# A change to a kernel

A Trainium2 kernel in raw Bass. Each change is traced through the code before it is run; then its result is given, and at the end why.

## The inputs

From the reference program:

~~~python
D_MODEL = 1024
BATCH = 1
SEQ = 512
DEPTH = 2
A_WIDTH = D_MODEL // 2
A_GROUPS = 4
A_GROUP_DIM = A_WIDTH // A_GROUPS
A_CHUNK = 128
HEAD_DIM = 64
B_HEADS = (D_MODEL // 2) // HEAD_DIM
B_KV_HEADS = 2
B_HPG = B_HEADS // B_KV_HEADS
B_WIDTH = B_HEADS * HEAD_DIM
KV_WIDTH = B_KV_HEADS * HEAD_DIM
N_BRANCH = 3
L_CMP = 32
STRIDE_CMP = 16
L_SEL = 64
N_SEL = 16
WINDOW = 256
QBLK = 128
SPLIT_SIZES = (A_WIDTH, A_WIDTH, B_WIDTH, KV_WIDTH, KV_WIDTH, KV_WIDTH, KV_WIDTH, KV_WIDTH, KV_WIDTH, B_HEADS * N_BRANCH)
IN_WIDTH = sum(SPLIT_SIZES)
POOL_WINDOWS = (2, 4, 8, 16)
POOL_GROUPS = 4
POOL_GROUP_DIM = D_MODEL // POOL_GROUPS
N_EXPERT_GROUPS = 4
EXPERTS_PER_GROUP = 8
D_EXPERT = 256
TOP_K_EXPERTS = 2
N_EVEN = (DEPTH + 1) // 2
N_ODD = DEPTH // 2
EPS = 1e-6
NEG_INF = -1e30
FORCE_SCORE = 1e4
kernel_name = 'hybrid_gmlp_nsa_pool_hmoe'
_drawn_inputs = setup_inputs
def setup_inputs(seed: int = 0) -> dict:
    key = jax.random.key(seed)
    keys = iter(jax.random.split(key, 32))
    def nrm(shape, scale):
        return jax.random.normal(next(keys), shape, jnp.float32) * scale
    def gain(shape, noise=0.05):
        return 1.0 + noise * jax.random.normal(next(keys), shape, jnp.float32)
    E, O, L = N_EVEN, N_ODD, DEPTH
    NG, EPG, F = N_EXPERT_GROUPS, EXPERTS_PER_GROUP, D_EXPERT
    return {
        'x': nrm((BATCH, SEQ, D_MODEL), 1.0),
        'mix_norm_even': gain((E, D_MODEL)),
        'w_in': nrm((E, D_MODEL, IN_WIDTH), D_MODEL ** -0.5),
        'a_v_gain': gain((E, A_GROUPS, A_GROUP_DIM)),
        'a_w_s': nrm((E, A_GROUPS, A_CHUNK, A_CHUNK), 0.5 * A_CHUNK ** -0.5),
        'a_b_s': gain((E, A_GROUPS, A_CHUNK), 0.1),
        'q_gain': gain((E, HEAD_DIM)),
        'k_gain': gain((E, N_BRANCH, HEAD_DIM)),
        'cmp_pe': nrm((E, L_CMP, HEAD_DIM), 0.5),
        'w_cmp_k': nrm((E, L_CMP, HEAD_DIM, HEAD_DIM), (L_CMP * HEAD_DIM) ** -0.5),
        'w_cmp_v': nrm((E, L_CMP, HEAD_DIM, HEAD_DIM), (L_CMP * HEAD_DIM) ** -0.5),
        'w_out': nrm((E, D_MODEL, D_MODEL), D_MODEL ** -0.5),
        'mix_norm_odd': gain((O, D_MODEL)),
        'w_pool': nrm((O, POOL_GROUPS, POOL_GROUP_DIM, POOL_GROUP_DIM), POOL_GROUP_DIM ** -0.5),
        'b_pool': nrm((O, POOL_GROUPS, POOL_GROUP_DIM), 0.01),
        'pool_scale': gain((O, D_MODEL), 0.1),
        'ffn_norm': gain((L, D_MODEL)),
        'w_router_group': nrm((L, D_MODEL, NG), D_MODEL ** -0.5),
        'b_router_group': nrm((L, NG), 0.01),
        'w_router_expert': nrm((L, D_MODEL, NG, EPG), D_MODEL ** -0.5),
        'b_router_expert': nrm((L, NG, EPG), 0.01),
        'w_exp_gate': nrm((L, NG, EPG, D_MODEL, F), D_MODEL ** -0.5),
        'w_exp_up': nrm((L, NG, EPG, D_MODEL, F), D_MODEL ** -0.5),
        'w_exp_down': nrm((L, NG, EPG, F, D_MODEL), F ** -0.5),
    }
def setup_inputs(seed=0):
    import zlib
    import numpy as np
    out = dict(_drawn_inputs(seed))
    spreads = {}
    factors = {'a_v_gain': 3.126,
     'k_gain': 3.462,
     'b_pool': 4.148,
     'b_router_group': 3.554,
     'b_router_expert': 2.988}
    for name, (base, spread) in spreads.items():
        noise = np.random.default_rng([zlib.crc32(name.encode()), seed]).standard_normal(out[name].shape)
        drawn = base * np.exp(spread * noise) if base else spread * noise
        out[name] = __import__('jax').numpy.asarray(drawn.astype(out[name].dtype))
    for name, factor in factors.items():
        out[name] = (out[name] * factor).astype(out[name].dtype)
    return out
~~~

## The kernel

This version passes the check below. Parts that the changes do not touch are left out, as marked.

~~~python
import concourse.bass as bass
from concourse import mybir
from contextlib import ExitStack
F32 = mybir.dt.float32
BF16 = mybir.dt.bfloat16
I32 = mybir.dt.int32
ALU = mybir.AluOpType
ACT = mybir.ActivationFunctionType
AX = mybir.AxisListType.X
P = 128
D = 1024
SEQ = 512
NB = SEQ // P
KD = D // P
NEG = -1e30
EPS = 1e-6
HD = 64
# ... lines 18 to 28 left out
def build(nc, t):
    ctx = ExitStack()
    with ctx:
        def sb(name, cols, dt=F32, parts=P):
            return ctx.enter_context(nc.sbuf_tensor(name, [parts, cols], dt))
        def sem(name):
            return ctx.enter_context(nc.semaphore(name))
        def sems(name, n):
            return [sem(f"{name}{i}") for i in range(n)]
        X = sb("x_rows", NB * D)
        NORM = sb("norm", 2 * NB * D)
        TMP = sb("tmp", 6144)
# ... lines 41 to 43 left out
        ident = sb("ident", P)
# ... lines 45 to 64 left out
        gains = sb("gains", 4 * KD)
        r_bias = sb("r_bias", LAYERS * 36)
        w_r = sb("w_r", KD * 36)
        b_s = sb("b_s", 4)
        q_gain = sb("q_gain", 1)
# ... lines 70 to 72 left out
        ssq = sb("ssq", 4 * NB)
        std = sb("std", 4 * NB)
        rstd = sb("rstd", 4 * NB)
        hsq = mix[:, 352:400]
        hstd = mix[:, 400:448]
        hrstd = mix[:, 448:496]
# ... lines 79 to 84 stand in the diff
        csq = mix[:, 704:708]
        early_out = mix[:, 708:712]
        weight = TMP[:, 5888:5896]
# ... lines 88 to 96 left out
        def bank(i):
            return ps[i // 2][:, i % 2, :]
        norm_dram = nc.dram_tensor("norm_rows", [SEQ, D], F32).ap()
        out_dram = nc.dram_tensor("expert_rows", [2 * SEQ, D], F32).ap()
        x3 = X[:, :].rearrange("p (b d) -> p b d", b=NB)
        xs = NORM[:, 0:4096].rearrange("p (b d) -> p b d", b=NB)
        xT = NORM[:, 4096:8192].rearrange("p (k t) -> p k t", k=KD)
        pooled = NORM[:, 4096:8192].rearrange("p (b k t) -> p b k t", b=NB, k=KD)
        YL = NORM[:, :].rearrange("p (k b d) -> p k b d", k=2, b=NB)
        wcmp = NORM[:, 0:4096].rearrange("p (w l e) -> p w l e", w=2, l=32)
        win = [W1[:, i * 4096:(i + 1) * 4096] for i in range(2)]
        kv = W1[:, 8192:11264].rearrange("p (b c) -> p b c", b=NB)
        ws_raw = W1[:, 11264:11776].rearrange("p (g s) -> p g s", g=4)
        wsT = W1[:, 11776:12288].rearrange("p (g t) -> p g t", g=4)
        wout = W1[:, 0:8192].rearrange("p (k n) -> p k n", k=KD)
# ... lines 112 to 133 left out
        xgT = TMP[:, 2048:3072].rearrange("p (k t) -> p k t", k=KD)
# ... lines 135 to 137 left out
        rx = [x.rearrange("p (k t) -> p k t", k=KD) for x in xg]
        dump = TMP[:, 3840:4864]
# ... lines 140 to 148 left out
        gain_v = gains[:, :].rearrange("p (n k) -> p n k", n=4)
        zeros = TMP[:, 0:1024]
        wg_rows = t["w_exp_gate"].rearrange("l g e (p k) f -> (l g e) p (k f)", k=KD)
        wu_rows = t["w_exp_up"].rearrange("l g e (p k) f -> (l g e) p (k f)", k=KD)
        wd_rows = t["w_exp_down"].rearrange("l g e (p j) d -> (l g e) p (j d)", j=2)
        CH = [("q", 1024, 512), ("kc_vc_ks_vs", 1536, 512), ("kw_vw_gates", 2048, 280),
# ... lines 155 to 157 left out
            return 0 if br == 0 else max(0, b - 2)
        def key_blocks(un):
            br, b, _ = un
# ... lines 161 to 166 stand in the diff
        s_wcmp = sem("wcmp_loaded")
        s_ws = sem("ws_loaded")
        s_wout = sem("wout_first_half_loaded")
# ... lines 170 to 173 left out
        s_sq = sem("norm_squares")
        s_ms = sem("norm_mean")
        s_sd = sem("norm_std")
        s_rs = sem("norm_rstd")
        s_xs = sems("norm_rows", NB)
        s_tp = sem("norm_transposed")
        s_ta = sem("norm_evac_act")
        s_tv = sem("norm_evac_dve")
        s_pj = sem("proj_done")
        s_pe_ = sem("proj_evac")
# ... lines 184 to 286 left out
        SMALL = 16 * 14
        MIX_BANK = [0, 2, 4, 6]
        LOGIT_BANK = [6, 0]
        def raw_bank(l, b):
            return (4, 0, 4, 0)[b] if l == 0 else (6, 6, 6, 2)[b]
# ... lines 292 to 298 stand in the diff
            return MAIN * l + i + 1
        def slot_fill(l, i):
            return i // 3 + 1 + (sum(SLOTS[0][k % 3] == SLOTS[1][i % 3] for k in range(MAIN)) if l else 0)
# ... lines 302 to 307 left out
        def x_ready(n, b):
            return [(s_x[b], 16), (s_x1, 2 * (b + 1)), (s_cb, b + 1), (s_x3, b + 1)][n]
# ... lines 310 to 325 left out
        def load_router(eng, l):
            wr = w_r[:, :].rearrange("p (k c) -> p k c", k=KD)
            eng.dma_start(wr[:, :, 0:4], t["w_router_group"][l].rearrange("(p k) g -> p k g", k=KD))\
               .then_inc(s_wr, 16)
            eng.dma_start(wr[:, :, 4:36], t["w_router_expert"][l].rearrange("(p k) g e -> p k (g e)", k=KD))\
# ... lines 331 to 333 left out
        def _(sp):
            gn = [t["mix_norm_even"][0], t["ffn_norm"][0], t["mix_norm_odd"][0], t["ffn_norm"][1]]
            def load_gain(n):
                if n == 2:
# ... lines 338 to 345 stand in the diff
                dst = win[ch % 2][:, 0:KD * n].rearrange("p (k n) -> p k n", k=KD)
                src = t["w_in"][0].rearrange("(p k) n -> p k n", k=KD)[:, :, c0:c0 + n]
                sp.dma_start(dst, src).then_inc(s_w[ch], 16)
            def load_gate_up(l, i, h):
                s = SLOTS[l][i % 3]
                e = l * NE + 2 * i
                c = slice(1024 * h, 1024 * h + 1024)
# ... lines 353 to 366 left out
            def load_down_half(l, i, h):
                s = SLOTS[l][i % 3]
                for a in range(2):
                    e = l * NE + 2 * i + a
                    c = slice(512 * h, 512 * h + 512)
# ... lines 372 to 378 stand in the diff
            rb = r_bias[:, :].rearrange("p (l c) -> p l c", l=LAYERS)
            sp.dma_start(rb[:, :, 0:4], t["b_router_group"].unsqueeze(0).to_broadcast([P, LAYERS, 4])).then_inc(s_small, 16)
            sp.dma_start(rb[:, :, 4:36], t["b_router_expert"].rearrange("l g e -> l (g e)").unsqueeze(0)
                          .to_broadcast([P, LAYERS, 32])).then_inc(s_small, 16)
            sp.dma_start(v_gain, t["a_v_gain"].rearrange("o g d -> o (g d)").to_broadcast([P, 512])).then_inc(s_small, 16)
            sp.dma_start(kc_gain[:, :], t["k_gain"][0, 0:1, :].to_broadcast([P, HD])).then_inc(s_small, 16)
            with nc.allow_non_contiguous_dma(reason="a few columns of small vectors"):
                for h in range(2):
                    r = slice(HD * h, HD * h + HD)
                    sp.dma_start(q_gain[r, :], t["q_gain"].rearrange("o d -> d o")).then_inc(s_small, 16)
                    sp.dma_start(k_gain[r, :], t["k_gain"][0, 1:3, :].rearrange("r d -> d r")).then_inc(s_small, 16)
                sp.dma_start(b_s[:, :], t["a_b_s"][0].rearrange("g t -> t g")).then_inc(s_small, 16)
                for h in range(2):
                    sp.dma_start(pe[HD * h:HD * h + HD, :], t["cmp_pe"][0].rearrange("l d -> d l")).then_inc(s_small, 16)
# ... lines 393 to 398 left out
            sp.dma_start(out_dram.rearrange("(r p) d -> p r d", p=P), zeros.unsqueeze(1).to_broadcast([P, 8, D]))\
              .then_inc(s_zst, 16)
            for ch in range(2, len(CH)):
                sp.wait_ge(s_pj, 4 * (ch - 1))
                load_win(ch)
                if ch == 2:
                    sp.wait_ge(s_tp, 2 * NB)
# ... lines 406 to 410 left out
            for g in range(2):
                rows = t["w_out"][0, 512 + 256 * g:768 + 256 * g, :]
                sp.dma_start(wout[HD * g:HD * g + HD, 4:8, :], rows.rearrange("(i d) n -> d i n", d=HD))\
# ... lines 414 to 416 left out
            for l in range(LAYERS):
                n = 1 + 2 * l
                if l == 0:
# ... lines 420 to 422 left out
                    sp.dma_start(pool_b, t["b_pool"].rearrange("o g e -> o (g e)").to_broadcast([P, D]))\
                      .then_inc(s_poolw, 16)
                    sp.dma_start(pool_sc, t["pool_scale"].to_broadcast([P, D])).then_inc(s_poolw, 16)
                for b in range(NB):
                    if l == 0 and b == NB - 1:
                        sp.wait_ge(s_ps, 2)
                        sp.wait_ge(s_pbs, 1)
# ... lines 430 to 436 stand in the diff
                    load_down(0, 1)
                sp.wait_ge(s_st, 16 * NB * (l + 1))
# ... lines 439 to 492 left out
            for b in range(NB):
                sp.wait_ge(s_cb, NB + b + 1)
                sp.dma_start(t["out"][0, b * P:(b + 1) * P, :], x3[:, b, :]).then_inc(s_out, 16)
            sp.wait_ge(s_out, 16 * NB)
        @block.gpsimd
        def _(pool):
            g = nc.gpsimd
            count = [0]
            def link(ins):
                count[0] += 1
                ins.then_inc(s_gp, 1)
                pool.wait_ge(s_gp, count[0])
# ... lines 505 to 598 left out
            def gain_router(l):
                pool.wait_ge(s_wr, 32 * (l + 1))
                wr = w_r[:, :].rearrange("p (k c) -> p k c", k=KD)
                g.tensor_tensor(wr, wr, gain_v[:, 1 + 2 * l, :].unsqueeze(2).to_broadcast([P, KD, 36]), ALU.mult)\
# ... lines 603 to 616 left out
            for i, w in enumerate((2, 4, 8, 16)):
                for m in (band, band0):
                    select(m[:, i, :], 0.0, 0, [[1, P]], -1)
                    select(m[:, i, :], 0.0, w - 1, [[-1, P]], 1)
                    link(g.tensor_tensor(m[:, i, :], m[:, i, :], ident[:, :], ALU.subtract))
# ... lines 622 to 624 left out
            scale = pool_sc.rearrange("p (g e) -> p g e", g=4)
            for i in range(2):
                wv = w_pool.rearrange("p (g i) e -> p g i e", g=4)[:, :, i, :]
                g.tensor_tensor(wv, wv, scale, ALU.mult).then_inc(s_ps, 1)
            link(g.tensor_tensor(pool_b, pool_b, pool_sc, ALU.mult))
            pool.sem_inc(s_pbs, 1)
# ... lines 631 to 637 stand in the diff
        def _(act):
            a = nc.scalar
            count = [0]
            def link(ins):
                count[0] += 1
                ins.then_inc(s_av, 1)
# ... lines 644 to 667 stand in the diff
                    act.wait_ge(s_pt2, b + 1)
                a.activation(xs[:, b, :], x3[:, b, :], ACT.Copy,
                             scale=rstd[:, n * NB + b:n * NB + b + 1]).then_inc(s_xs[b], 1)
            def raw_out(l, b):
                act.wait_ge(s_rt, NB * l + b + 1)
                a.activation(rx[b % 2][:, 4:8, :], bank(raw_bank(l, b) + 1).rearrange("p (k t) -> p k t", k=4),
                             ACT.Copy).then_inc(s_rxa, 1)
            def pooled_out(b):
                act.wait_ge(s_pt2, b + 1)
                for k in range(4, 8):
                    ins = a.activation(pooled[:, b, k, :], bank(2 * (b % 2) + 1)[:, (k - 4) * P:(k - 3) * P], ACT.Copy,
                                       scale=gain_v[:, 2, k:k + 1])
                ins.then_inc(s_p2a, 1)
            loads = [0]
# ... lines 682 to 714 stand in the diff
                for b in range(NB):
                    proj_tile(ch, b)
            act.wait_ge(s_pe_, 12)
            a.activation(squares.rearrange("p (b c) -> p b c", b=NB), q, ACT.Square).then_inc(s_hs, 1)
            sq2 = squares2.rearrange("p (r b c) -> p r b c", r=2, b=NB)
            a.activation(sq2[:, 0], kv[:, :, 256:384], ACT.Square).then_inc(s_hs, 1)
# ... lines 721 to 726 stand in the diff
            def k_out(r):
                act.wait_ge(s_mt, 7 + r)
# ... lines 729 to 735 stand in the diff
            q_out(0)
            q_out(1)
            q_out(2)
            act.wait_ge(s_mean, 2)
            a.activation(csq[0:HD, 1:2], csq[0:HD, 0:1], ACT.Sqrt).then_inc(s_std, 1)
# ... lines 741 to 746 left out
            a.activation(vstd[:, :], vsq[:, :], ACT.Sqrt).then_inc(s_std, 1)
            a.activation(early_out[:, 0:1], rstd[:, 0:1], ACT.Exp)
            act.wait_ge(s_cs, 1)
            a.activation(scT[:, 0, :], bank(5), ACT.Copy).then_inc(s_csr, 1)
            def exps(n):
# ... lines 752 to 754 left out
                for h in range(2):
                    ins = a.activation(prob[:, n % 2, h, 0:width], bank(2 * (n % 2) + h)[:, 0:width], ACT.Exp,
# ... lines 757 to 759 left out
            def values_out(b):
                act.wait_ge(s_pv, b + 1)
                a.activation(xT[:, 4:8, b * P:(b + 1) * P], bank(6).rearrange("p (i t) -> p i t", i=4), ACT.Copy)\
                 .then_inc(s_ob, 1)
            def cmp_probs_out(j):
                act.wait_ge(s_c4, j + 1)
                a.activation(pcT[:, 4 * j:4 * j + 4, :], bank(5).rearrange("p (j t) -> p j t", j=4), ACT.Copy)\
                 .then_inc(s_c5, 1)
            def v_norm(b):
                act.wait_ge(s_vn, 1)
                for gg in range(4):
                    vv = v[:, b, gg * P:(gg + 1) * P]
                    ins = a.activation(vv, vv, ACT.Copy, scale=vrstd[:, 4 * b + gg:4 * b + gg + 1])
                ins.then_inc(s_vn, 1)
            def gated_out(k):
                act.wait_ge(s_yt, k + 1)
                a.activation(xT[:, k, :], bank(7), ACT.Copy).then_inc(s_yc, 1)
# ... lines 777 to 779 left out
            for n, un in enumerate(UNITS):
                nb = key_blocks(un)
                act.wait_ge(s_pt, n + 1)
                a.activation(pT[:, n % 2, 0:nb], ps[2][:, :, :].rearrange("p c n -> p (c n)")[:, 0:256 * nb]
                             .rearrange("p (a h t) -> p a h t", h=2, t=P), ACT.Copy).then_inc(s_pa, 1)
# ... lines 785 to 788 left out
                if n == 2:
                    act.wait_ge(s_c1, 3)
                    a.activation(sc, sc, ACT.Exp).then_inc(s_c2, 1)
# ... lines 792 to 799 left out
                if n == 9:
                    act.wait_ge(s_pe_, 20)
                    a.activation(u, u, ACT.Gelu).then_inc(s_pe_, 1)
# ... lines 803 to 807 left out
            def route(l):
                act.wait_ge(s_r1, l + 1)
                a.activation(rt["expo"], rt["exin"], ACT.Exp).then_inc(s_r2, 1)
                load_table(ACT.Silu)
            def experts(l):
                n = 1 + 2 * l
                def slots_out():
                    for k in range(4):
                        ins = a.activation(xgT[:, k, :], bank(0)[:, k * P:(k + 1) * P], ACT.Copy,
                                           scale=gain_v[:, n, k:k + 1])
# ... lines 818 to 822 left out
                def rows_out(i):
# ... lines 824 to 828 left out
                    a.activation(ys[i % 2][:, 0:512], bank(4), ACT.Copy).then_inc(s_yr, 1)
                act.wait_ge(s_xp, pair(l, 0))
                slots_out().then_inc(s_xe, 1)
                for i in range(MAIN):
# ... lines 833 to 843 left out
                    if i == 2:
                        act.wait_ge(s_pmt, l + 1)
                        a.activation(pair_mix, bank(6), ACT.Copy).then_inc(s_pmr, 1)
                    if i == OV:
# ... lines 848 to 850 left out
                        with act.Fori(1, OVER_PAIRS + 1) as j:
                            with act.If(n_over + 1 > j):
# ... lines 853 to 860 left out
                                a.activation(ys[0][:, 0:512], bank(4), ACT.Copy).then_inc(v_act[l], 1)
# ... lines 862 to 867 left out
                for h in range(2):
                    act.wait_ge(s_y, pair(l, MAIN - 1)) if h else act.wait_ge(s_lh, l + 1)
                    a.activation(ys[1][:, 512 * h:512 * h + 512], bank(4 + h), ACT.Copy).then_inc(s_ly, 1)
# ... lines 871 to 883 left out
            root(1, 3)
            raw_out(0, 3)
            rows(1, 3)
            load_table(ACT.Exp)
            route(0)
            experts(0)
            for b in range(NB):
                square(2, b, dump)
                root(2, b)
# ... lines 893 to 895 left out
            square(3, 0, dump)
            pooled_out(2)
            root(3, 0)
            rows(3, 0)
            square(3, 1, dump)
            raw_out(1, 0)
            root(3, 1)
            pooled_out(3)
            rows(3, 1)
            square(3, 2, dump)
            raw_out(1, 1)
            root(3, 2)
            rows(3, 2)
            square(3, 3, dump)
            raw_out(1, 2)
            root(3, 3)
            raw_out(1, 3)
            rows(3, 3)
            load_table(ACT.Exp)
# ... lines 915 to 917 left out
        def _(dve):
            ve = nc.vector
            count = [0]
            def link(ins):
                count[0] += 1
                ins.then_inc(s_dv, 1)
                dve.wait_ge(s_dv, count[0])
            def tt(out, in0, in1, op):
# ... lines 926 to 939 stand in the diff
                ve.tensor_scalar(std[:, c], ssq[:, c], 1.0 / D, EPS, ALU.mult, ALU.add).then_inc(s_ms, 1)
            def rroot(n, b):
                dve.wait_ge(s_sd, stat(n, b))
                c = slice(n * NB + b, n * NB + b + 1)
                ve.reciprocal(rstd[:, c], std[:, c]).then_inc(s_rs, 1)
# ... lines 945 to 948 left out
            def mixer_add(b, half):
                dve.wait_ge(s_op, 2 * b + half + 1)
                dst = x3[:, b, half * 512:half * 512 + 512]
                tt(dst, dst, out_bank(b, half), ALU.add).then_inc(s_x1, 1)
            def far_rows(l, b):
                dve.wait_ge(s_yl[b], 32 * (l + 1))
                link(ve.scalar_tensor_tensor(x3[:, b, :], YL[:, 0, b, :], far_weight[:, b:b + 1], x3[:, b, :],
                                             ALU.mult, ALU.add))
                link(ve.scalar_tensor_tensor(x3[:, b, :], YL[:, 1, b, :], far_weight[:, 4 + b:5 + b], x3[:, b, :],
                                             ALU.mult, ALU.add))
            def last_rows(l, b, h):
                dve.wait_ge(s_lm, 8 * l + 2 * b + h + 1)
                dst = x3[:, b, 512 * h:512 * h + 512]
# ... lines 962 to 964 left out
            def pooled_out(b):
                dve.wait_ge(s_pt2, b + 1)
                tt(pooled[:, b, 0:4, :], bank(2 * (b % 2)).rearrange("p (k t) -> p k t", k=4),
                   bc(gain_v[:, 2, 0:4], 2, [P, 4, P]), ALU.mult).then_inc(s_p2v, 1)
            def pool_add(b):
                dve.wait_ge(s_po, b + 1)
# ... lines 971 to 984 stand in the diff
            link(ve.tensor_reduce(hsq[:, 32:48], squares2.rearrange("p (a d) -> p a d", d=HD), AX, ALU.add))
            ve.tensor_scalar(hsq[:, :], hsq[:, :], 1.0 / HD, EPS, ALU.mult, ALU.add).then_inc(s_mean, 1)
            link(ve.tensor_scalar(gate[:, :], gate[:, :], 1.0, None, ALU.add))
            ve.reciprocal(gate[:, :], gate[:, :])
            dve.wait_ge(s_std, 1)
            link(ve.reciprocal(hrstd[:, :], hstd[:, :]))
            qv = q.rearrange("p b (h d) -> p b h d", d=HD)
            hv = hrstd[:, 0:32].rearrange("p (b h) -> p b h", b=NB)
            for b in range(NB):
                tt(qv[:, b], qv[:, b], bc(hv[:, b], 2, [P, NH, HD]), ALU.mult).then_inc(s_qk_n, 1)
            for r in range(2):
                c0 = 256 + 256 * r
                for b in range(NB):
                    kk = kv[:, b, c0:c0 + 128].rearrange("p (g d) -> p g d", g=2)
                    ks = hrstd[:, 32 + 8 * r + 2 * b:34 + 8 * r + 2 * b]
                    ins = tt(kk, kk, bc(ks, 2, [P, 2, HD]), ALU.mult)
                ins.then_inc(s_qk_n, 1)
            dve.wait_ge(s_cz, 2)
            for r in range(2):
# ... lines 1004 to 1006 left out
                for half in range(2):
                    src = rawT[:, r, 16 * half:16 * half + 496].rearrange("p (n j) -> p j n", j=16)
                    ins = tt(cmp_in[r][:, 16 * half:16 * half + 16, 0:31], src,
                             bc(pe[:, 16 * half:16 * half + 16], 2, [P, 16, 31]), ALU.add)
# ... lines 1011 to 1021 left out
            link(ve.tensor_copy(kcn[0:HD, 0:HD], bank(2)[0:HD, 0:HD]))
            link(tt(kcsq[0:HD, :], kcn[0:HD, 0:HD], kcn[0:HD, 0:HD], ALU.mult))
            link(ve.tensor_reduce(csq[0:HD, 0:1], kcsq[0:HD, :], AX, ALU.add))
            ve.tensor_scalar(csq[0:HD, 0:1], csq[0:HD, 0:1], 1.0 / HD, EPS, ALU.mult, ALU.add).then_inc(s_mean, 1)
# ... lines 1026 to 1034 left out
            ve.tensor_copy(kcn[0:HD, HD:2 * HD], kcn[0:HD, 0:HD]).then_inc(s_kn, 1)
# ... lines 1036 to 1040 left out
            ve.tensor_scalar(vsq[:, :], vsq[:, :], 1.0 / P, EPS, ALU.mult, ALU.add).then_inc(s_mean, 1)
# ... lines 1042 to 1051 left out
            def cmp_shift():
                dve.wait_ge(s_c1, 2)
                link(ve.tensor_reduce(cmax[:, :], scf, AX, ALU.max))
                tt(scf, scf, bc(cmax[:, :], 2, [P, NB * NH, 32]), ALU.subtract).then_inc(s_c1, 1)
# ... lines 1056 to 1061 left out
            def cmp_scale():
# ... lines 1063 to 1065 left out
                tt(scf, scf, bc(csum[:, :], 2, [P, NB * NH, 32]), ALU.mult).then_inc(s_c3, 1)
# ... lines 1067 to 1070 left out
            def gated(gg):
                dve.wait_ge(s_pe_, 21)
# ... lines 1073 to 1076 left out
            def gated_out(k):
                dve.wait_ge(s_yt, k + 1)
                ve.tensor_copy(xT[:, k, :], bank(5)).then_inc(s_yv, 1)
# ... lines 1080 to 1105 left out
            ve.reciprocal(vrstd[:, :], vstd[:, :]).then_inc(s_vn, 1)
# ... lines 1107 to 1150 left out
                if n == 30:
                    mixer_add(2, 1)
            def route(l):
# ... lines 1154 to 1160 stand in the diff
                def first_max(src, n, mx, eq, tmp, mi, hot):
                    v3 = lambda ap: ap.rearrange("p (b n) -> p b n", b=NB)
                    link(ve.tensor_reduce(mx, src, AX, ALU.max))
                    link(tt(v3(eq), src, bc(mx, 2, [P, NB, n]), ALU.is_equal))
                    link(ve.scalar_tensor_tensor(v3(tmp), v3(eq), -64.0, bc(col32[:, 0:n], 1, [P, NB, n]),
                                                 ALU.mult, ALU.add))
                    link(ve.tensor_reduce(mi, v3(tmp), AX, ALU.min))
                    link(tt(v3(hot), v3(tmp), bc(mi, 2, [P, NB, n]), ALU.is_equal))
                first_max(lgt[:, :, 0:4], 4, rt["gmax"], rt["eq4"], rt["t4"], rt["gmin"], rt["ghot"])
                tt(rt["exin"][:, 0:16].rearrange("p (b n) -> p b n", b=NB), lgt[:, :, 0:4],
                   bc(rt["gmax"], 2, [P, NB, 4]), ALU.subtract)
# ... lines 1172 to 1174 left out
                link(tt(prod, le, bc(ghot, 3, [P, NB, 4, 8]), ALU.mult))
# ... lines 1176 to 1183 left out
                for c, h in enumerate((rt["h1"], rt["h2"])):
                    ins = tt(O[:, c], bc(h.rearrange("p (b e) -> p b e", b=NB), 2, [P, NB, 4, 8]),
                             bc(ghot, 3, [P, NB, 4, 8]), ALU.mult)
# ... lines 1187 to 1193 left out
                link(ve.reciprocal(weight[:, 0:4], rt["p1"]))
# ... lines 1195 to 1309 left out
            rroot(1, 3)
# ... lines 1311 to 1315 left out
            for b in range(1, NB):
                far_rows(0, b)
                mean(2, b - 1)
                last_rows(0, b, 0)
                rroot(2, b - 1)
# ... lines 1321 to 1323 left out
            mean(2, 3)
            rroot(2, 3)
            pool_add(0)
            pooled_out(2)
            mean(3, 0)
            rroot(3, 0)
            pool_add(1)
            raw_out(1, 0)
            mean(3, 1)
            pooled_out(3)
            rroot(3, 1)
            pool_add(2)
            raw_out(1, 1)
            mean(3, 2)
            rroot(3, 2)
            pool_add(3)
            raw_out(1, 2)
            mean(3, 3)
            raw_out(1, 3)
            rroot(3, 3)
# ... lines 1344 to 1347 left out
                for h in range(2):
                    last_rows(1, b, h)
        @block.tensor
# ... lines 1351 to 1368 stand in the diff
            def raw_rows(l, b):
                pe_.wait_ge(*x_ready(1 + 2 * l, b))
                if l and b == 0:
                    pe_.wait_ge(s_cb, NB)
                xv = x3[:, b, :].rearrange("p (c k) -> p k c", k=KD)
                for k in range(KD):
                    ins = te.transpose(bank(raw_bank(l, b) + k // 4)[:, (k % 4) * P:(k % 4 + 1) * P], xv[:, k, :],
                                       ident[:, :])
                ins.then_inc(s_rt, 1)
            def logits(l, b):
                wr = w_r[:, :].rearrange("p (k c) -> p k c", k=KD)
# ... lines 1380 to 1382 left out
                for k in range(KD):
                    ins = mm(bank(LOGIT_BANK[l])[:, b * 36:(b + 1) * 36], rx[b % 2][:, k, :], wr[:, k, :],
# ... lines 1385 to 1393 stand in the diff
                i = 4 * ch + b
                if b == 0:
# ... lines 1396 to 1402 stand in the diff
            def transpose_blocks(o, src, c0):
# ... lines 1404 to 1410 stand in the diff
            transpose_blocks(bank(0), kv, 0)
            transpose_blocks(bank(1), kv, P)
            project(3, 0)
            project(3, 1)
# ... lines 1415 to 1422 left out
            for l in range(32):
                for w in range(2):
                    for g in range(2):
                        r = slice(64 * g, 64 * g + 64)
                        o = 64 * w + 32 * g
                        ins = mm(bank(2)[o:o + 32, 0:HD], cmp_in[w][r, l, :], wcmp[r, w, l, :],
                                 start=(l == 0), stop=(l == 31), tile_position=(64 * g, o))
            ins.then_inc(s_cm, 1)
            project(3, 2)
# ... lines 1432 to 1434 left out
            transpose_blocks(bank(1), kv, 256)
            pe_.wait_ge(s_mta, 3)
            transpose_blocks(bank(3), kv, 512)
            project(3, 3)
            pe_.wait_ge(s_kn, 1)
            pe_.wait_ge(s_vb, 1)
            te.transpose(bank(2)[:, 0:64], kcn[0:64, :], ident[0:64, 0:64]).then_inc(s_kt, 1)
            def gate_rows(b, k0, k1):
                w = win[0].rearrange("p (k n) -> p k n", k=KD)
                if k0 == 0:
                    pe_.wait_ge(s_w[4], 16)
                    pe_.wait_ge(s_pe_, 16 + b)
                for k in range(k0, k1):
                    ins = mm(bank(7), xT[:, k, b * P:(b + 1) * P], w[:, k, :], start=(k == 0), stop=(k == KD - 1))
                if k1 == KD:
# ... lines 1450 to 1461 left out
            def cmp_scores():
                pe_.wait_ge(s_kv, 1)
                pe_.wait_ge(s_pe_, 16)
# ... lines 1465 to 1493 left out
            def spatial(gg):
                if gg == 0:
                    pe_.wait_ge(s_wsm, 1)
                    pe_.wait_ge(s_vg, NB)
                    pe_.wait_ge(s_pe_, 20)
# ... lines 1499 to 1528 left out
            def between(n):
# ... lines 1530 to 1537 left out
                if n == 9:
                    pe_.wait_ge(s_pe_, 20)
# ... lines 1540 to 1628 left out
            def experts(l):
                def slots_in(x):
                    xv = x.rearrange("p (c k) -> p k c", k=KD)
# ... lines 1632 to 1692 left out
                with pe_.Fori(1, OVER_PAIRS + 1) as j:
                    with pe_.If(n_over + 1 > j):
# ... lines 1695 to 1699 left out
                        gate_up(w, range(KD)).then_inc(v_pe[l], 1)
# ... lines 1701 to 1729 left out
                        pe_.wait_ge(s_ly, 2 * l + h + 1)
                        mm(bank(MIX_BANK[b] + h), pair_mix[:, b * P:(b + 1) * P], ys[1][:, 512 * h:512 * h + 512],
                           start=True, stop=True).then_inc(s_lm, 1)
# ... lines 1733 to 1739 stand in the diff
                for c in range(KD):
                    g, i = c // 2, c % 2
                    xv = xs[:, :, g * 256:(g + 1) * 256].rearrange("p b (c i) -> p b i c", i=2)[:, :, i, :]
                    o = bank(2 * (b % 2) + c // 4)[:, (c % 4) * P:(c % 4 + 1) * P]
                    ins = mm(o, xv[:, b, :], (band0 if b == 0 else band)[:, g, :], start=True, stop=(b == 0))
                    if b:
                        ins = mm(o[:, 0:16], xv[:, b - 1, :], spill[:, g, :], start=False, stop=True)
# ... lines 1747 to 1780 left out
_INS = ['x', 'mix_norm_even', 'w_in', 'a_v_gain', 'a_w_s', 'a_b_s', 'q_gain', 'k_gain', 'cmp_pe', 'w_cmp_k',
# ... lines 1782 to 1799 left out
~~~

## The check

Each version is built for the chip and then run in the instruction-level simulator with its race detector on. The run must end, and the outputs must be finite and agree with the reference within bounds. A version can fail by a data race, a semaphore race, a deadlock, NaN or inf, wrong values, a read of memory that it has not written, or a refusal by the build. The simulator fills memory that was never written with NaN and refuses most reads of bytes that still belong to an earlier tile. The race detector takes semaphore waits and drains, with what follows from them, as order. Queue order serves between TensorE's matmuls and transposes, except in the row-tile case below; on another engine it does not order a compute instruction's write after an earlier compute instruction's read, whatever the distance. It also counts as data races, when nothing orders them, two engines on one PSUM bank and 32-partition quadrant, reads included; two matmuls from different row tiles of one tiling mode into one bank and quadrant; and two Pool instructions in which different Q7 cores both read or both write the same 16 partitions, the cores being counted from each operand's start partition. A wait on an engine's compute instruction covers its earlier compute instructions. Most reads of SBUF or PSUM bytes last written under another tensor's name are refused, padding included.

## Change 1, to the kernel above

~~~diff
--- before.py
+++ after.py
@@ -79,6 +79,7 @@
         vsq = mix[:, 496:512]
         vstd = mix[:, 512:528]
         vrstd = mix[:, 528:544]
+        minus_rstd = vrstd[:, 0:NB]
         gate = mix[:, 544:640]
         cmax = mix[:, 640:672]
         csum = mix[:, 672:704]
@@ -161,6 +162,7 @@
             return b + 1 - first_key(br, b)
         s_x = sems("x_loaded", NB)
         s_w = sems("win_loaded", len(CH))
+        s_w0b = sem("first_win_second_half_loaded")
         s_gain = sem("first_gain_loaded")
         s_small = sem("small_loaded")
         s_wr = sem("router_loaded")
@@ -292,7 +294,7 @@
         def out_bank(b, half):
             return bank(7) if b < NB - 1 else bank(2 + half)
         def stat(n, b):
-            return 1 + NB * (n - 1) + b + 1 if n else 1
+            return NB * n + b + 1
         HALVED = (3, 4, 14, 15)
         OV = 9
         def pair(l, i):
@@ -338,8 +340,9 @@
                     return sp.dma_start(gain_v[:, n, :].rearrange("p (g i) -> p g i", g=4),
                                         gn[n].rearrange("(g p i) -> p g i", g=4, i=2))
                 return sp.dma_start(gain_v[:, n, :], gn[n].rearrange("(p k) -> p k", k=KD))
-            for b in range(NB):
+            def load_x(b):
                 sp.dma_start(x3[:, b, :], t["x"][0, b * P:(b + 1) * P, :]).then_inc(s_x[b], 16)
+            load_x(0)
             load_gain(0).then_inc(s_gain, 16)
             def load_win(ch):
                 _, c0, n = CH[ch]
@@ -372,7 +375,13 @@
                     sp.dma_start(dn[s][:, a, :].rearrange("p (j d) -> p j d", j=2)[:, :, c],
                                  t["w_exp_down"].rearrange("l g e (p j) d -> (l g e) p j d", j=2)[e, :, :, c])\
                       .then_inc(s_last if h else s_dnl[s], 16)
-            load_win(0)
+            w_first = t["w_in"][0].rearrange("(p k) n -> p k n", k=KD)
+            for h in range(2):
+                ks = slice(4 * h, 4 * h + 4)
+                sp.dma_start(win[0].rearrange("p (k n) -> p k n", k=KD)[:, ks, :],
+                             w_first[:, ks, CH[0][1]:CH[0][1] + 512]).then_inc(s_w0b if h else s_w[0], 16)
+            for b in range(1, NB):
+                load_x(b)
             load_win(1)
             for n in (1, 2, 3):
                 load_gain(n).then_inc(s_small, 16)
@@ -430,7 +439,7 @@
                         load_down(0, 2)
                         sp.wait_ge(s_op, 2 * NB)
                         load_gate_up(0, 1, 0)
-                    sp.wait_ge(s_xs[b], n + 1)
+                    sp.wait_ge(s_xs[b], n)
                     sp.dma_start(norm_dram[b * P:(b + 1) * P, :], xs[:, b, :]).then_inc(s_st, 16)
                 if l == 0:
                     load_gate_up(0, 1, 1)
@@ -631,7 +640,7 @@
             pool.wait_ge(s_zst, 16)
             experts(0)
             for b in range(NB):
-                pool.wait_ge(s_xs[b], 3)
+                pool.wait_ge(s_xs[b], 2)
                 g.tensor_tensor(x3[:, b, :], x3[:, b, :], pool_b, ALU.add).then_inc(s_pb, 1)
             experts(1)
         @block.scalar
@@ -644,24 +653,16 @@
                 act.wait_ge(s_av, count[0])
             def square(n, b, o):
                 act.wait_ge(*x_ready(n, b))
-                if n:
+                if n or b:
                     act.wait_ge(s_sq, NB * n + b)
                 a.activation(o, x3[:, b, :], ACT.Square,
                              accum_out=ssq[:, n * NB + b:n * NB + b + 1]).then_inc(s_sq, 1)
-            def norm0():
-                for b in range(NB):
-                    square(0, b, xs[:, b, :])
-                act.wait_ge(s_ms, 1)
-                a.activation(std[:, 0:NB], std[:, 0:NB], ACT.Sqrt).then_inc(s_sd, 1)
-                act.wait_ge(s_rs, 1)
-                for b in (0, 2):
-                    a.activation(xs[:, b, :], x3[:, b, :], ACT.Copy, scale=rstd[:, b:b + 1]).then_inc(s_xs[b], 1)
             def root(n, b):
                 act.wait_ge(s_ms, stat(n, b))
                 c = slice(n * NB + b, n * NB + b + 1)
                 a.activation(std[:, c], std[:, c], ACT.Sqrt).then_inc(s_sd, 1)
             def rows(n, b):
-                act.wait_ge(s_rs, stat(n, b))
+                act.wait_ge(s_rs, stat(n, b) + 1)
                 if n == 3 and b < NB - 1:
                     act.wait_ge(s_pt2, b + 2)
                 if n == 3:
@@ -682,33 +683,39 @@
             def load_table(f):
                 a.activation(table_out[:, loads[0]:loads[0] + 1], rstd[:, 0:1], f)
                 loads[0] += 1
-            def norm_evac(n):
-                for b in range(NB):
-                    act.wait_ge(s_tp, 2 * b + 2)
-                    for k in range(4):
-                        ins = a.activation(xT[:, 4 + k, b * P:(b + 1) * P],
-                                           bank(2 * (b % 2) + 1)[:, k * P:(k + 1) * P], ACT.Copy,
-                                           scale=gain_v[:, n, 4 + k:5 + k])
-                    ins.then_inc(s_ta, 1)
-            norm0()
+            def x_out(b):
+                act.wait_ge(s_tp, 2 * b + 2)
+                for k in range(4):
+                    ins = a.activation(xT[:, 4 + k, b * P:(b + 1) * P], bank(2 * (b % 2) + 1)[:, k * P:(k + 1) * P], ACT.Copy,
+                                       scale=gain_v[:, 0, 4 + k:5 + k])
+                ins.then_inc(s_ta, 1)
             act.wait_ge(s_gain, 16)
-            norm_evac(0)
+            x_out(0)
+            square(0, 0, dump)
+            root(0, 0)
+            for b in range(1, NB):
+                x_out(b)
+                square(0, b, dump)
+                root(0, b)
             act.wait_ge(s_small, SMALL)
-            link(a.activation(q_gain[:, :], q_gain[:, :], ACT.Copy, scale=HD ** -0.5))
             def proj_tile(ch, b):
                 i = 4 * ch + b
                 act.wait_ge(s_pj, i + 1)
                 src = bank(4 + i % 4)
+                own = rstd[:, b:b + 1]
                 if ch == 0:
+                    act.wait_ge(s_rs, stat(0, b))
                     a.activation(q[:, b, :].rearrange("p (i g d) -> p g i d", i=4, g=2),
-                                 src.rearrange("p (g i d) -> p g i d", g=2, i=4), ACT.Copy).then_inc(s_pe_, 1)
+                                 src.rearrange("p (g i d) -> p g i d", g=2, i=4), ACT.Copy, scale=own).then_inc(s_pe_, 1)
                 elif ch == 1:
-                    a.activation(kv[:, b, 0:512], src, ACT.Copy).then_inc(s_pe_, 1)
+                    a.activation(kv[:, b, 0:512], src, ACT.Copy, scale=own).then_inc(s_pe_, 1)
                 elif ch == 2:
-                    a.activation(kv[:, b, 512:768], src[:, 0:256], ACT.Copy)
-                    a.activation(gate[:, b * 24:(b + 1) * 24], src[:, 256:280], ACT.Exp, scale=-1.0).then_inc(s_pe_, 1)
+                    act.wait_ge(s_rs, stat(0, NB - 1) + 1)
+                    a.activation(kv[:, b, 512:768], src[:, 0:256], ACT.Copy, scale=own)
+                    a.activation(gate[:, b * 24:(b + 1) * 24], src[:, 256:280], ACT.Exp,
+                                 scale=minus_rstd[:, b:b + 1]).then_inc(s_pe_, 1)
                 else:
-                    a.activation(v[:, b, :], src, ACT.Gelu).then_inc(s_pe_, 1)
+                    a.activation(v[:, b, :], src, ACT.Gelu, scale=own).then_inc(s_pe_, 1)
                     act.wait_ge(s_pe_, i + 1)
                     a.activation(v_squares[:, b, :], v[:, b, :], ACT.Square).then_inc(s_vs, 1)
             for ch in range(3):
@@ -721,6 +728,8 @@
             a.activation(sq2[:, 1], kv[:, :, 512:640], ACT.Square).then_inc(s_hs, 1)
             act.wait_ge(s_mean, 1)
             a.activation(hstd[:, :], hsq[:, :], ACT.Sqrt).then_inc(s_std, 1)
+            act.wait_ge(s_small, SMALL)
+            link(a.activation(q_gain[:, :], q_gain[:, :], ACT.Copy, scale=HD ** -0.5))
             def q_out(i):
                 act.wait_ge(s_mt, 3 + i)
                 a.activation(qT[:, i, :], bank((0, 1, 3, 0)[i]), ACT.Copy, scale=q_gain[:, 0:1]).then_inc(s_mta, 1)
@@ -729,7 +738,7 @@
                 a.activation(kT[:, r, :], bank((1, 3)[r]), ACT.Copy, scale=k_gain[:, r:r + 1]).then_inc(s_mta, 1)
             def gate_rows_out(b):
                 act.wait_ge(s_pj, 17 + b)
-                a.activation(u[:, b, :], bank(7), ACT.Copy).then_inc(s_pe_, 1)
+                a.activation(u[:, b, :], bank(7), ACT.Copy, scale=rstd[:, b:b + 1]).then_inc(s_pe_, 1)
             proj_tile(3, 0)
             proj_tile(3, 1)
             act.wait_ge(s_cm, 1)
@@ -926,14 +935,6 @@
                 return ve.tensor_tensor(out, in0, in1, op)
             def bc(ap, axis, shape):
                 return ap.unsqueeze(axis).to_broadcast(shape)
-            def norm0():
-                dve.wait_ge(s_sq, NB)
-                ve.tensor_scalar(std[:, 0:NB], ssq[:, 0:NB], 1.0 / D, EPS, ALU.mult, ALU.add).then_inc(s_ms, 1)
-                dve.wait_ge(s_sd, 1)
-                ve.reciprocal(rstd[:, 0:NB], std[:, 0:NB]).then_inc(s_rs, 1)
-                dve.wait_ge(s_rs, 1)
-                for b in (1, 3):
-                    ve.tensor_scalar(xs[:, b, :], x3[:, b, :], rstd[:, b:b + 1], None, ALU.mult).then_inc(s_xs[b], 1)
             def mean(n, b):
                 dve.wait_ge(s_sq, NB * n + b + 1)
                 c = slice(n * NB + b, n * NB + b + 1)
@@ -971,14 +972,20 @@
                 dve.wait_ge(s_pb, b + 1)
                 xb = X[:, b * D:(b + 1) * D].rearrange("p (a n) -> p a n", a=2)
                 tt(xb, xb, ps[2][:, :, :], ALU.add).then_inc(s_x3, 1)
-            def norm_evac(n):
-                for b in range(NB):
-                    dve.wait_ge(s_tp, 2 * b + 1)
-                    tt(xT[:, 0:4, b * P:(b + 1) * P], bank(2 * (b % 2)).rearrange("p (k t) -> p k t", k=4),
-                       bc(gain_v[:, n, 0:4], 2, [P, 4, P]), ALU.mult).then_inc(s_tv, 1)
-            norm0()
+            def x_out(b):
+                dve.wait_ge(s_tp, 2 * b + 1)
+                tt(xT[:, 0:4, b * P:(b + 1) * P], bank(2 * (b % 2)).rearrange("p (k t) -> p k t", k=4),
+                   bc(gain_v[:, 0, 0:4], 2, [P, 4, P]), ALU.mult).then_inc(s_tv, 1)
             dve.wait_ge(s_gain, 16)
-            norm_evac(0)
+            x_out(0)
+            mean(0, 0)
+            for b in range(1, NB):
+                rroot(0, b - 1)
+                x_out(b)
+                mean(0, b)
+            rroot(0, NB - 1)
+            dve.wait_ge(s_rs, stat(0, NB - 1))
+            ve.tensor_scalar(minus_rstd, rstd[:, 0:NB], -1.0, None, ALU.mult).then_inc(s_rs, 1)
             dve.wait_ge(s_small, SMALL)
             dve.wait_ge(s_hs, 3)
             ve.tensor_reduce(hsq[:, 0:32], squares.rearrange("p (a d) -> p a d", d=HD), AX, ALU.add)
@@ -1154,7 +1161,7 @@
                 lgt = rt["lgt"].rearrange("p (b c) -> p b c", b=NB)
                 n = 1 + 2 * l
                 dve.wait_ge(s_lg, NB * (l + 1))
-                dve.wait_ge(s_rs, stat(n, NB - 1))
+                dve.wait_ge(s_rs, stat(n, NB - 1) + 1)
                 link(tt(lgt, bank(LOGIT_BANK[l])[:, 0:144].rearrange("p (b c) -> p b c", b=NB),
                         bc(rstd[:, n * NB:(n + 1) * NB], 2, [P, NB, 36]), ALU.mult))
                 link(tt(lgt, lgt, bc(r_bias[:, l * 36:(l + 1) * 36], 1, [P, NB, 36]), ALU.add))
@@ -1351,18 +1358,16 @@
         def _(pe_):
             te = nc.tensor
             mm = te.matmul
-            def norm_transpose(n):
-                for b in range(NB):
-                    pe_.wait_ge(s_xs[b], n + 1)
-                    if b >= 2:
-                        pe_.wait_ge(s_tv, b - 1)
-                        pe_.wait_ge(s_ta, b - 1)
-                    xv = xs[:, b, :].rearrange("p (c k) -> p k c", k=KD)
-                    for k in range(KD):
-                        ins = te.transpose(bank(2 * (b % 2) + k // 4)[:, (k % 4) * P:(k % 4 + 1) * P],
-                                           xv[:, k, :], ident[:, :])
-                        if k % 4 == 3:
-                            ins.then_inc(s_tp, 1)
+            def x_transpose(b):
+                pe_.wait_ge(s_x[b], 16)
+                if b >= 2:
+                    pe_.wait_ge(s_tv, b - 1)
+                    pe_.wait_ge(s_ta, b - 1)
+                xv = x3[:, b, :].rearrange("p (c k) -> p k c", k=KD)
+                for k in range(KD):
+                    ins = te.transpose(bank(2 * (b % 2) + k // 4)[:, (k % 4) * P:(k % 4 + 1) * P], xv[:, k, :], ident[:, :])
+                    if k % 4 == 3:
+                        ins.then_inc(s_tp, 1)
             def keep_warm(n, o):
                 for _ in range(n):
                     mm(o, identb, masks[:, 0:512], start=True, stop=True)
@@ -1385,9 +1390,6 @@
                              start=(k == 0), stop=(k == KD - 1))
                 ins.then_inc(s_lg, 1)
             pe_.wait_ge(s_const, 1)
-            norm_transpose(0)
-            pe_.wait_ge(s_tv, NB)
-            pe_.wait_ge(s_ta, NB)
             def project(ch, b):
                 n = CH[ch][2]
                 w = win[ch % 2][:, 0:KD * n].rearrange("p (k n) -> p k n", k=KD)
@@ -1396,7 +1398,12 @@
                     pe_.wait_ge(s_w[ch], 16)
                 if i >= 4:
                     pe_.wait_ge(s_pe_, i - 3)
+                if ch == 0:
+                    pe_.wait_ge(s_tv, b + 1)
+                    pe_.wait_ge(s_ta, b + 1)
                 for k in range(KD):
+                    if i == 0 and k == 4:
+                        pe_.wait_ge(s_w0b, 16)
                     ins = mm(bank(4 + i % 4)[:, 0:n], xT[:, k, b * P:(b + 1) * P], w[:, k, :],
                              start=(k == 0), stop=(k == KD - 1))
                 ins.then_inc(s_pj, 1)
@@ -1404,7 +1411,15 @@
                 for b in range(NB):
                     ins = te.transpose(o[:, b * P:(b + 1) * P], src[:, b, c0:c0 + P], ident[:, :])
                 ins.then_inc(s_mt, 1)
-            for ch in range(3):
+            x_transpose(0)
+            project(0, 0)
+            x_transpose(1)
+            x_transpose(2)
+            project(0, 1)
+            x_transpose(3)
+            project(0, 2)
+            project(0, 3)
+            for ch in range(1, 3):
                 for b in range(NB):
                     project(ch, b)
             pe_.wait_ge(s_pe_, 8)
@@ -1733,7 +1748,7 @@
             route(0)
             experts(0)
             def pool_rows(b):
-                pe_.wait_ge(s_xs[b], 3)
+                pe_.wait_ge(s_xs[b], 2)
                 if b >= 2:
                     pe_.wait_ge(s_p2v, b - 1)
                     pe_.wait_ge(s_p2a, b - 1)
~~~

### Trace

1. Hunks in order.
 - `minus_rstd` names mix columns 528:532, inside `vrstd`.
 - A new semaphore `s_w0b` appears.
 - `stat` becomes `NB*n+b+1`.
 - SP loads x block 0, the gain, the first weight window in two halves, then x blocks 1 to 3.
 - The `s_xs` waits drop by one on SP, Pool and PE.
 - ACT loses `norm0`; squares go to `dump`; `rows` waits `stat+1`; `x_out` replaces `norm_evac`; projections take `scale=own`; the gates take `minus_rstd`; the q_gain link moves down; u takes a scale.
 - DVE loses `norm0`, gets `x_out` with mean/rroot per block, and writes `minus_rstd`; its `route` waits `stat+1`.
 - PE transposes x3 directly and interleaves with `project(0, b)`.

2. Algebra. Before, xT was (x·rstd·gain) transposed; now it is (x·gain) transposed, with rstd owed. The matmul `mm(bank(4 + i % 4)[:, 0:n], xT[:, k, b*P:(b+1)*P], w...)` puts tokens on output partitions, so a [P,1] scale `rstd[:, b:b+1]` is the per-token factor. Consumers: q, kv 0:512, kv 512:768, the gates, v (ch 3), and u through `gate_rows_out`. All six are scaled. The gates compute exp(-rstd·z), and v computes Gelu(rstd·z), since ACTIVATE forms func(scale·in+bias) (the Trainium skill, ScalarE page). Nothing owed remains among printed consumers.

3. Counts for n=0. `s_sq` takes 4, `s_ms` 4 (mean), `s_sd` 4 (root), and `s_rs` 4 from rroot plus 1 from `minus_rstd`. For n=1, b=0: `square` waits s_sq ≥ 4; mean waits 5; root waits s_ms ≥ stat=5, the fifth increment; rroot waits s_sd ≥ 5; its increment makes s_rs 6, and `rows` waits stat+1=6. For n=3, b=3: stat=16, `rows` waits 17, and the total is 16+1=17. `route` for n=1 waits stat(1,3)+1=9, which is 5+4. The offset is on s_rs alone, and it is applied there alone.

4. `s_xs[b]`. n=0 no longer increments it, so rows(1), (2), (3) give 1, 2, 3. SP waits n: 1 for l=0, 3 for l=1. Pool's add and `pool_rows` wait 2, after rows(2,b) has read x3. These agree.

5. Could the start deadlock?
 - PE: x_transpose(0) needs s_x[0]; project(0,0) needs s_tv ≥ 1, s_ta ≥ 1, the weights, and s_w0b at k=4. All those DMAs are issued by SP with no wait between.
 - ACT: x_out(0) at s_tp ≥ 2, square(0,0), then root(0,0) waits s_ms ≥ 1. DVE: x_out(0), then mean(0,0) waits s_sq ≥ 1, already issued by ACT; then rroot(0,0) waits s_sd ≥ 1.
 - Block 1: s_tp 3 and 4 come from x_transpose(1), after project(0,0), which does not need ACT to evacuate its bank.
 - x_transpose(2) needs s_tv, s_ta ≥ 1; project(0,1) needs 2; x_transpose(3) needs 2; project(0,3) needs 4.
 - Only after its four x_outs does ACT start proj_tile; project(1,0), i=4, waits s_pe_ ≥ 1 and follows project(0,3), which needs only the x_outs. ACT's s_rs wait of 5 at ch 2 is met by DVE, which by then waits on nothing of ACT's later than root(0,3). No cycle forms.

6. PSUM. x_transpose(b) writes banks 0,1 (even b) or 2,3 (odd b); DVE reads the even-numbered bank and ACT the odd-numbered one, so the two never share. At b=2 the waits s_tv, s_ta ≥ 1 cover x_out(0); at b=3, value 2 covers x_out(1). project(0,b) uses banks 4 to 7, one each. The removed waits `s_tv, NB` and `s_ta, NB` stood before the later `transpose_blocks(bank(0), kv, 0)`; project(0,3) waits for 4 of each, ahead of it on PE. Closed.

7. Split weight load. Half 0 covers k 0:4 with s_w[0]=16, half 1 covers k 4:8 with s_w0b=16. The k==4 wait at i=0 precedes every later read on the same engine. Separate semaphores avoid the shared-count hazard that the Trainium skill's DMA page describes. win[0] is reloaded for ch 2 after s_pj ≥ 4, when all four ch 0 projections are done.

8. Who writes rstd before its reads? ch 0 waits `s_rs, stat(0, b)`; after b=3 that is 4, so ch 1 is covered. ch 2 waits 5, covering minus_rstd. ch 3 and u follow. DVE itself waits s_rs ≥ 4 before reading rstd for minus_rstd, so its same-engine read is fenced.

9. Does the `vrstd` alias clobber minus_rstd while the gates read it? `ve.reciprocal(vrstd...)` needs vstd, from an ACT Sqrt that increments s_std after the v tiles. The gate exps precede that Sqrt on ACT, and a wait covers earlier instructions. The wait between them is in a left-out line, unchanged by the diff; the dataflow requires it.

10. `dump`, TMP 3840:4864, now written early. Square after square is fenced by s_sq ≥ b. zeros is TMP 0:1024, disjoint. Could other early data live there? The views of squares, cmp_in and q stand in left-out lines. ACT-written ones come after s_rs or s_pe_ waits that follow the squares. An early Pool memset or DMA into that range would race, but no printed line shows one. Previously the squares landed in xs; staying there would have overlapped wcmp in NORM 0:4096, whose load waits only for s_tp = 8; dump avoids this.

11. x3 hazards: PE and ACT read x3 before `mixer_add` overwrites it. PE's transposes precede s_op on the same engine; ACT's squares are covered by s_sq waits in mean. PE waits s_x[b] and ACT waits x_ready(0,b) before reading.

12. The q_gain link: `s_small` is waited again before it, the self-wait follows, and q_out comes after. k_gain is read later still. The SMALL count stays 14: three gains, two router biases, v_gain, kc_gain, four head gains, b_s, two pe. x_out needs only the gain 0 columns, under s_gain on both engines.

13. Weighing: counts, banks, scales and start order all close. The riskiest new access is the early write to `dump`; printed lines order it by s_sq and keep it clear of `zeros`, with only hidden TMP views in doubt. Next is minus_rstd under vrstd, closed by the ch 2 wait of s_rs ≥ 5 and the s_std chain. The forecast is that the version passes.

Verdict before the run: it passes the check (chance of passing: 82 in 100).

### Result

The version passed the check. It also gave the right result on a Trainium2 chip.

## Why change 1 passed

A near version deadlocked:

~~~text
DeadlockException: Deadlock detected!
simulate(): machine quiescent with 34 timeline(s) still parked — deadlock:
  core 0 I-106: parked on SemWait { wait: SyncWait { sync_type: semaphore, id: 124, ant_name: Some("norm_rows0"), wait_mode: sem_ge_imm, wait_value: Some(2), wait_reg: None }, receive_overhead_ns: 0 }
  core 0 I-1502: parked on SemWait { wait: SyncWait { sync_type: semaphore, id: 187, ant_name: Some("slots_transposed"), wait_mode: sem_ge_imm, wait_value: Some(1), wait_reg: None }, receive_overhead_ns: 8 }
[cut]
~~~

From that version to this one:

~~~diff
--- before.py
+++ after.py
@@ -440,5 +440,5 @@
                         sp.wait_ge(s_op, 2 * NB)
                         load_gate_up(0, 1, 0)
-                    sp.wait_ge(s_xs[b], n + 1)
+                    sp.wait_ge(s_xs[b], n)
                     sp.dma_start(norm_dram[b * P:(b + 1) * P, :], xs[:, b, :]).then_inc(s_st, 16)
                 if l == 0:
@@ -641,5 +641,5 @@
             experts(0)
             for b in range(NB):
-                pool.wait_ge(s_xs[b], 3)
+                pool.wait_ge(s_xs[b], 2)
                 g.tensor_tensor(x3[:, b, :], x3[:, b, :], pool_b, ALU.add).then_inc(s_pb, 1)
             experts(1)
@@ -1749,5 +1749,5 @@
             experts(0)
             def pool_rows(b):
-                pe_.wait_ge(s_xs[b], 3)
+                pe_.wait_ge(s_xs[b], 2)
                 if b >= 2:
                     pe_.wait_ge(s_p2v, b - 1)
~~~

The easiest break is the count on `s_xs[b]`. The removed `norm0` blocks gave each of these semaphores one increment at n=0; now only `rows(1, b)`, `rows(2, b)` and `rows(3, b)` raise it, to 1, 2 and 3. The code therefore needs thresholds one lower: SP's `sp.wait_ge(s_xs[b], n)` waits for 1 and 3, and the waits in Pool and `pool_rows` want 2.

The near version kept the old thresholds. Its I-106 is parked on `norm_rows0` at 2, which among the printed waits of that version fits only SP's `n + 1` at l=0, b=0. Value 2 comes from `rows(2, 0)`, which ACT issues after `experts(0)`. The expert phase likely needs the rows that SP stores in `norm_dram`, since I-1502 waits on `slots_transposed`; those gather lines are left out. So SP waits on work that waits on SP.

The other two lines would also stall. A 3 in `pool_rows` needs `rows(3, b)`, which needs `s_x3` from `pool_add`, which waits `s_po`, presumably raised from `pool_rows` output. SP's 4 at l=1 would never be reached. Pool's 3 needs the same `rows(3, b)`, while `pool_add` waits for `s_pb`, which Pool raises only after that wait. None of these stalls was run alone.

The rule comes from the code: a threshold must be reachable by the increments issued ahead of it.

The trace in hindsight. The forecast was right. Step 4 decided it: it recounted `s_xs[b]` as 1, 2, 3 and matched all three waits.

Step 10 has one false statement: "whose load waits only for s_tp = 8". SP also passes `sp.wait_ge(s_pj, 4 * (ch - 1))`, which is 4 at ch=2, before that wait; the load itself is left out.

Step 9 rested on a left-out wait, though a printed one closes it: DVE's `dve.wait_ge(s_hs, 3)` covers the ACT gate exps that precede those squares. Step 10 also rested on hidden TMP views; the run reported no race there.

To carry over. When a change removes the first increment of a semaphore, recount every wait on it across all engines, and check that each threshold is reached by an increment that does not itself depend on the waiter.
